# A change to a kernel

A Trainium2 kernel in Tile for eight cores. Each change is traced through the code before it is run; then its result is given, and at the end why.

## The inputs

From the reference program:

~~~python
D_MODEL = 1024
BATCH = 1
SEQ = 512
DEPTH = 2
HEAD_DIM = 64
MIX_WIDTH = D_MODEL
FOURIER_WIDTH = MIX_WIDTH // 2
N_HEADS = (MIX_WIDTH - FOURIER_WIDTH) // HEAD_DIM
N_KV_HEADS = 2
KV_GROUP = N_HEADS // N_KV_HEADS
WINDOW = 128
BLOCK = 128
ROPE_THETA = 10000.0
D_FF = 2816
CONV_WIDTH = 3
EPS = 1e-6
Q_COLS = N_HEADS * HEAD_DIM
KV_COLS = N_KV_HEADS * HEAD_DIM
IN_COLS = FOURIER_WIDTH + Q_COLS + 2 * KV_COLS
kernel_name = "hybrid_fourier_swa_convffn_encoder"
_drawn_inputs = setup_float32
def setup_float32(seed: int = 0) -> dict:
    key = jax.random.key(0)
    ks = jax.random.split(key, 16)
    f32 = jnp.float32
    res_scale = (2.0 * DEPTH) ** -0.5
    def nrm(k, shape, scale):
        return jax.random.normal(k, shape, f32) * scale
    return {
        "x": nrm(ks[0], (BATCH, SEQ, D_MODEL), 1.0),
        "norm1": 1.0 + nrm(ks[1], (DEPTH, D_MODEL), 0.02),
        "w_in": nrm(ks[2], (DEPTH, D_MODEL, IN_COLS), D_MODEL ** -0.5),
        "w_fourier": nrm(ks[3], (DEPTH, FOURIER_WIDTH, FOURIER_WIDTH), FOURIER_WIDTH ** -0.5),
        "b_fourier": nrm(ks[4], (DEPTH, FOURIER_WIDTH), 0.02),
        "q_norm": 1.0 + nrm(ks[5], (DEPTH, HEAD_DIM), 0.02),
        "k_norm": 1.0 + nrm(ks[6], (DEPTH, HEAD_DIM), 0.02),
        "sink": nrm(ks[7], (DEPTH, N_HEADS), 0.5),
        "g_fourier_out": 1.0 + nrm(ks[8], (DEPTH, FOURIER_WIDTH), 0.02),
        "g_attn_out": 1.0 + nrm(ks[9], (DEPTH, Q_COLS), 0.02),
        "w_o": nrm(ks[10], (DEPTH, MIX_WIDTH, D_MODEL), MIX_WIDTH ** -0.5 * res_scale),
        "norm2": 1.0 + nrm(ks[11], (DEPTH, D_MODEL), 0.02),
        "w_up": nrm(ks[12], (DEPTH, D_MODEL, 2 * D_FF), D_MODEL ** -0.5),
        "conv_w": nrm(ks[13], (DEPTH, CONV_WIDTH, 2 * D_FF), CONV_WIDTH ** -0.5),
        "conv_b": nrm(ks[14], (DEPTH, 2 * D_FF), 0.02),
        "w_down": nrm(ks[15], (DEPTH, D_FF, D_MODEL), D_FF ** -0.5 * res_scale),
    }
def setup_float32(seed=0):
    import zlib
    import numpy as np
    out = dict(_drawn_inputs(seed))
    spreads = {}
    factors = {'norm1': 3.169,
     'b_fourier': 3.3,
     'q_norm': 6.724,
     'k_norm': 7.362,
     'sink': 8.0,
     'g_fourier_out': 6.714,
     'g_attn_out': 5.834,
     'norm2': 5.515,
     'conv_b': 5.217}
    for name, (base, spread) in spreads.items():
        noise = np.random.default_rng([zlib.crc32(name.encode()), seed]).standard_normal(out[name].shape)
        drawn = base * np.exp(spread * noise) if base else spread * noise
        out[name] = __import__('jax').numpy.asarray(drawn.astype(out[name].dtype))
    for name, factor in factors.items():
        out[name] = (out[name] * factor).astype(out[name].dtype)
    return out
def setup_inputs():
    return {k: jnp.asarray(v).astype(jnp.bfloat16) for k, v in setup_float32(0).items()}
~~~

## The kernel

This version passes the check below.

~~~python
import numpy as np
import ml_dtypes
import concourse.bass as bass
from concourse import mybir
from concourse.libnrt import PhysicalAddress
from concourse.replica_groups import get_dma_mask_from_physical, logical_to_physical_core_id
BF = mybir.dt.bfloat16
HF = mybir.dt.float16
F32 = mybir.dt.float32
I32 = mybir.dt.int32
ACTF = mybir.ActivationFunctionType
ALU = mybir.AluOpType
ALL = ("core_a", "core_b", "hbm")
GROUPS = [list(range(8))]
NEG = -60000.0
CQ = 2.0 ** -20 / 1e-6
HS = (slice(0, 64), slice(64, 128))
def input_shard_spec():
    return {"w_down": (None, ALL, None), "x": (None, ALL, None)}
def _tok(r, f):
    return 64 * r + f
def _consts():
    bf = ml_dtypes.bfloat16
    n = 512
    own = np.array([[_tok(r, f) for f in range(64)] for r in range(8)])
    gtok = np.array([[[_tok(r, 4 * p + g) for g in range(4)] for p in range(16)] for r in range(8)]).reshape(128, 4)
    idx = np.arange(n)
    ang = 2.0 * np.pi * ((idx[:, None] * idx[None, :]) % n) / n
    C = np.cos(ang) / np.sqrt(n)
    S = np.sin(ang) / np.sqrt(n)
    dft = np.stack([C, -S], 0)[:, 0:128].reshape(2, 128, 128, 4).transpose(1, 3, 0, 2).copy()
    dft[:, 1] *= -1.0
    seq = np.zeros((8, 128, 4, 2, 64), np.float32)
    for r in range(8):
        seq[r, :, :, 0, :] = C[gtok][:, :, own[r]]
        seq[r, :, :, 1, :] = S[gtok][:, :, own[r]]
    d = 64
    inv = 1.0 / (10000.0 ** (np.arange(0, d, 2, dtype=np.float32) / d))
    a = own[:, None, :].astype(np.float32) * inv[None, :, None]
    cos = np.cos(a)
    sin = np.sin(a)
    cos64 = np.concatenate([cos, cos], 1)
    sin64 = np.concatenate([-sin, sin], 1)
    rope = np.stack([np.concatenate([cos64, cos64], 1), np.concatenate([sin64, sin64], 1)], 2)
    natural = own.reshape(-1)
    maskT = np.where(np.abs(own[:, :, None] - natural[None, None, :]) <= 128, 0.0, NEG)
    seld = np.zeros((128, 112), np.float32)
    for p in range(128):
        seld[p, 48 + p % 16] = 1.0
    return {
        "seld": seld.astype(bf),
        "dft": dft.reshape(128, -1).astype(np.float16),
        "seq": seq.reshape(8 * 128, 512).astype(np.float16),
        "rope": rope.reshape(8 * 128, 128).astype(np.float32),
        "maskT": maskT.reshape(8 * 64, 512).astype(np.float16),
    }
def kernel(tc, ins, outs):
    nc = tc.nc
    K = {k: nc.inline_tensor(v, name="cst_" + k) for k, v in _consts().items()}
    out = outs[0]
    from contextlib import ExitStack
    with ExitStack() as st:
        cp = st.enter_context(tc.sbuf_pool(name="const", bufs=1))
        wp = st.enter_context(tc.sbuf_pool(name="wts", bufs=1))
        ap = st.enter_context(tc.sbuf_pool(name="act", bufs=1))
        tp = st.enter_context(tc.sbuf_pool(name="tmp", bufs=1))
        tq = st.enter_context(tc.sbuf_pool(name="tmp2", bufs=2))
        pools = {t: st.enter_context(tc.psum_pool(name="ps" + t, bufs=n)) for t, n in (("a", 2), ("t", 4), ("b", 1), ("s", 1))}
        def ct(shape, dt, name):
            return cp.tile(shape, dt, name=name)
        dma = nc.sync.dma_start
        eye = ct([128, 128], BF, "eye")
        nc.gpsimd.memset(eye[:], 1.0)
        nc.gpsimd.affine_select(out=eye[:], in_=eye[:], compare_op=ALU.is_equal, fill=0.0, base=0,
                                pattern=[[-1, 128]], channel_multiplier=1)
        eye = eye[:]
        mats = ct([128, 4, 128], BF, "mats")
        perm, blk64, dupm, swpm = [mats[:, i, :] for i in range(4)]
        ev = eye.rearrange("p (a b c) -> p a b c", a=2, b=2)
        pv4 = perm.rearrange("p (a b c) -> p a b c", a=2, b=2)
        for b_ in range(2):
            nc.gpsimd.tensor_copy(pv4[:, :, b_], ev[:, :, 1 - b_])
        nc.gpsimd.tensor_copy(dupm.rearrange("p (a b) -> p a b", a=2), eye[:, 0:64].unsqueeze(1).to_broadcast([128, 2, 64]))
        nc.gpsimd.tensor_copy(swpm.rearrange("p (a b) -> p a b", a=2), perm[:, 0:64].unsqueeze(1).to_broadcast([128, 2, 64]))
        nc.vector.memset(blk64, 0.0)
        for o in (slice(0, 64), slice(64, 128)):
            nc.vector.memset(blk64[o, o], 1.0 / 64)
        selw = ct([128, 136], HF, "selw")
        nc.vector.memset(selw[:], 0.0)
        for i2 in range(2):
            nc.vector.memset(selw[64 * i2:64 * i2 + 64, 8 + i2:9 + i2], 1.0 / 64)
        bck = ct([128, 4, 128], HF, "bck")
        nc.vector.memset(bck[:], 0.0)
        cmat = ct([128, 5, 128], BF, "cmat")
        one1k, one512, c30, epsm, epsq = [cmat[:, i, :] for i in range(5)]
        hi = float(ml_dtypes.bfloat16(1e-6))
        for ap_, v in ((one1k, 1.0 / 1024), (epsm, 0.0), (epsm[0:1], hi), (epsm[32:33], 1e-6 - hi),
                       (one512, 1.0 / 512), (c30, 2.0 ** -30), (epsq, 0.0), (epsq[0:1], hi * 2.0 ** -20),
                       (epsq[32:33], (1e-6 - hi) * 2.0 ** -20)):
            nc.vector.memset(ap_, v)
        prowq = ct([4, 64], BF, "prowq")
        prow1 = ct([16, 128], BF, "prow1")
        nc.scalar.dma_start(out=prow1[:], in_=ins["norm1"][:, :].rearrange("l (k p) -> (l k) p", p=128))
        xr = ct([64, 1024], BF, "xr")
        dma(out=xr[:], in_=ins["x"][0])
        prow2 = ct([16, 128], BF, "prow2")
        upad = [ct([128, 514], HF, f"upad{i}") for i in range(2)]
        for u_ in upad:
            nc.vector.memset(u_[:], 0.0)
        prow = ct([128, 128], BF, "prow")
        nc.gpsimd.memset(prow[:], 0.0)
        W = [{}, {}]
        for l in range(2):
            W[l]["up"] = wp.tile([128, 8, 2, 352], BF, name=f"wup{l}")
            W[l]["dn"] = wp.tile([128, 3, 1024], BF, name=f"wdn{l}")
        def load_in(l, parts, us=(0, 4)):
            wi = ins["w_in"][l].rearrange("(k p) c -> p k c", p=128)
            res = []
            for nm in parts:
                lo, n = {"kv": (1024, 256), "u": (0, 512), "q": (512, 512)}[nm]
                if nm not in W[l]:
                    W[l][nm] = wp.tile([128, 8, n], BF, name="w" + nm)
                d = 8 if nm == "kv" else 4
                for c in (0,) if nm == "kv" else us:
                    res.append(dma(out=W[l][nm][:, c:c + d, :], in_=wi[:, c:c + d, lo:lo + n]))
            return res
        bfp = [ct([128, 512], BF, f"bfp{l}") for l in range(2)]
        for l in range(2):
            nc.gpsimd.memset(bfp[l][:], 0.0)
        def load_f(l):
            W[l]["f"] = wp.tile([128, 4, 512], BF, name="wf")
            return [dma(out=W[l]["f"][:, m:m + 2], in_=ins["w_fourier"][l].rearrange("(p m) c -> p m c", m=4)[:, m:m + 2])
                    for m in (0, 2)] + [dma(out=bfp[l][0:1, :], in_=ins["b_fourier"][l:l + 1, :])]
        def load_oa(l, hhs=(0, 1)):
            if "oa" not in W[l]:
                W[l]["oa"] = wp.tile([128, 4, 1024], BF, name="woa")
            return [dma(out=W[l]["oa"][64 * hh:64 * hh + 64],
                        in_=ins["w_o"][l, 512 + 256 * hh:768 + 256 * hh, :].rearrange("(i d) c -> d i c", d=64))
                    for hh in hhs]
        def load_of(l, es=(0, 1)):
            if "of" not in W[l]:
                W[l]["of"] = wp.tile([128, 4, 1024], BF, name="wof")
            return [dma(out=W[l]["of"][:, :, 512 * e:512 * e + 512],
                        in_=ins["w_o"][l, 0:512, 512 * e:512 * e + 512].rearrange("(k p) c -> p k c", p=128)) for e in es]
        def load_up(l, gvs=(0, 1), ks_=((0, 8),)):
            wu_ = ins["w_up"][l].rearrange("(k p) f -> p k f", p=128)
            return [dma(out=W[l]["up"][:, k0:k1, gv, :], in_=wu_[:, k0:k1, bass.ds(pid * 352 + 2816 * gv, 352)])
                    for gv in gvs for k0, k1 in ks_]
        def load_dn(l):
            wd_ = ins["w_down"][l]
            return [dma(out=W[l]["dn"][:, 0:2, :], in_=wd_[0:256, :].rearrange("(j p) c -> p j c", p=128)),
                    dma(out=W[l]["dn"][0:96, 2, :], in_=wd_[256:352, :])]
        load_in(0, ["kv"])
        load_in(0, ["q"], (0,))
        dma(out=prowq[0:2, :], in_=ins["q_norm"][:, :])
        dma(out=prowq[2:4, :], in_=ins["k_norm"][:, :])
        sinkb = ct([128, 16], BF, "sinkb")
        sk = ins["sink"].tensor if hasattr(ins["sink"], "tensor") else ins["sink"]
        dma(out=sinkb[:], in_=bass.AP(tensor=sk, offset=0, ap=[[0, 128], [1, 16]]))
        pid = nc.sync.partition_id()
        rope = ct([128, 2, 64], F32, "rope")
        dma(out=rope[:].rearrange("p a b -> p (a b)"), in_=K["rope"][bass.ds(pid * 128, 128), :])
        load_in(0, ["q"], (4,))
        seq = ct([128, 2, 576], HF, "seq")
        kkt = ct([128, 2, 2, 512], HF, "kkt")
        kk = [[kkt[:, l, hh, :] for hh in range(2)] for l in range(2)]
        qq = ct([128, 2, 4, 64], HF, "qq")
        def load_mask(l):
            return [dma(out=kkt[o, l, hh, :], in_=K["maskT"][bass.ds(pid * 64, 64), :])
                    for hh, o in ((0, slice(64, 128)), (1, slice(0, 64)))]
        load_in(0, ["u"])
        load_mask(0)
        dft = ct([128, 4, 2, 128], HF, "dft")
        crow = ct([8, 2, 352], BF, "crow")
        def load_dft():
            r = [dma(out=seq[:, 0, 0:512], in_=K["seq"][bass.ds(pid * 128, 128), :])]
            r += [dma(out=dft[:].rearrange("p a b c -> p (a b c)"), in_=K["dft"][:, :])]
            return r + load_f(0)
        seld = ct([128, 112], BF, "seld")
        eyef = ct([128, 128], F32, "eyef")
        def load_rows():
            d_ = dma
            d_(out=prow[32:40, :], in_=ins["g_fourier_out"][:, :].rearrange("l (k p) -> (l k) p", p=128))
            for hh in range(2):
                d_(out=prow[40:48, 64 * hh:64 * hh + 64],
                   in_=ins["g_attn_out"][:, 256 * hh:256 * hh + 256].rearrange("l (i d) -> l i d", d=64))
            d_(out=prow2[:], in_=ins["norm2"][:, :].rearrange("l (k p) -> (l k) p", p=128))
        def load_rest():
            r = []
            r.append(dma(out=crow[0:6], in_=ins["conv_w"][:, :, :].rearrange("l t (g c) -> (l t) g c", g=2)[:, :, bass.ds(pid * 352, 352)]))
            r.append(dma(out=crow[6:8], in_=ins["conv_b"][:, :].rearrange("l (g c) -> l g c", g=2)[:, :, bass.ds(pid * 352, 352)]))
            return r + load_oa(0) + load_of(0) + load_up(0, (0,))
        ones64 = ct([128, 64], BF, "ones64")
        nc.vector.memset(ones64[:], 1.0)
        dum = ct([128, 4], F32, "dum")
        selb_eye = ct([128, 128], HF, "eyh")
        def psum(shape, dt=F32, tag="a"):
            return pools[tag].tile(shape, dt, name="p" + tag, tag=tag)
        def warm(n, tag="t"):
            pw = psum([128, 512], F32, tag)
            for _ in range(n):
                nc.tensor.matmul(pw[:], eye, mats[:, 0:4, :], start=True, stop=True)
        def gate(d, on=None):
            tc.add_manual_dep(d.ins, (on or cc.last_trigger).ins.name,
                              mybir.DependencyInfo(mybir.DependencyClass.Sync, mybir.DependencyReason.DATA),
                              reason="bulk load after the send")
        def chain(ops):
            for a_, b_ in zip(ops, ops[1:]):
                tc.add_manual_dep(b_.ins, a_.ins.name, mybir.DependencyInfo(
                    mybir.DependencyClass.NoSync, mybir.DependencyReason.SCHED_ONLY), reason="order")
        st.enter_context(tc.manual_schedule(engines={mybir.EngineType.PE, mybir.EngineType.Activation, mybir.EngineType.Pool}))
        nc.scalar.activation(dum[:, 2:3], ones64[:, 0:1], ACTF.Abs_reciprocal_sqrt)
        xT = ap.tile([128, 8, 64], F32, name="xT0")
        xps = []
        for e in (1, 0):
            pt = psum([128, 4, 64], BF)
            for k in range(4):
                nc.tensor.transpose(pt[:, k, :], xr[:, 512 * e + 128 * k:512 * e + 128 * k + 128], eye[0:64, 0:64])
            xps.insert(0, pt)
        for e in range(2):
            nc.vector.tensor_copy(xT[:, 4 * e:4 * e + 4], xps[e][:])
        pn_ = psum([128, 16], BF, "s")
        nc.tensor.transpose(pn_[:], prow1[:], eye[0:16, 0:16])
        par1 = ct([128, 16], F32, "par1")
        nc.vector.tensor_copy(par1[:], pn_[:])
        warm(2)
        nc.gpsimd.tensor_copy(bck[0:8].rearrange("p j (h c) -> p (j h) c", h=2),
                              eye[0:8, 0:8].unsqueeze(2).to_broadcast([8, 8, 64]))
        sinkf = ct([128, 8], F32, "sinkf")
        nsink = ct([128, 8], F32, "nsink")
        par = ct([128, 128], F32, "par")
        cpar = ct([128, 6, 8], F32, "cpar")
        ctab = ct([128, 2, 2, 2, 64], F32, "ctab")
        def params_qk(mid):
            parq = ct([64, 4], BF, "parq")
            pp_ = psum([64, 4], BF, "t")
            nc.tensor.transpose(pp_[:], prowq[:], eye[0:4, 0:4])
            nc.vector.tensor_copy(parq[:], pp_[:])
            mid()
            pq_ = psum([128, 2, 4], F32, "t")
            for a_ in range(2):
                nc.tensor.matmul(pq_[:, a_, :], (dupm, swpm)[a_][0:64, :], parq[:], start=True, stop=True)
            gq = ct([128, 2, 4], F32, "gq")
            nc.vector.tensor_copy(gq[:], pq_[:])
            for l in range(2):
                for qi in (1, 0):
                    for cs in range(2):
                        nc.gpsimd.tensor_scalar(ctab[:, l, qi, cs, :], rope[:, cs, :],
                                                gq[:, cs, 2 * qi + l:2 * qi + l + 1],
                                                (0.125 if qi == 0 else 1.0) * (CQ ** 0.5 if l else 1.0), ALU.mult, ALU.mult)
        def params_sink():
            for i2 in range(2):
                hs = slice(64 * i2, 64 * i2 + 64)
                src = sinkb[hs].rearrange("p (c i) -> p i c", i=2)[:, i2]
                nc.gpsimd.tensor_copy(sinkf[hs], src)
                nc.gpsimd.tensor_scalar(nsink[hs], src, -1.0, None, ALU.mult)
        def params_rest():
            pp_ = psum([128, 128], BF, "t")
            nc.tensor.transpose(pp_[:], prow[:], eye)
            nc.vector.tensor_copy(par[:], pp_[:])
        par2 = ct([128, 16], F32, "par2")
        def params_norm2():
            pp_ = psum([128, 16], BF, "t")
            nc.tensor.transpose(pp_[:], prow2[:], eye[0:16, 0:16])
            nc.vector.tensor_copy(par2[:], pp_[:])
        def params_conv():
            pc_ = psum([128, 6, 8], BF, "t")
            for gv in range(2):
                for j in range(3):
                    sz = 128 if j < 2 else 96
                    nc.tensor.transpose(pc_[0:sz, 3 * gv + j, :], crow[:, gv, 128 * j:128 * j + sz], eye[0:8, 0:8])
            cv_, pv_ = [t_[:].rearrange("p (g j) c -> p g j c", g=2) for t_ in (cpar, pc_)]
            nc.scalar.copy(cv_[:, :, 0:2], pv_[:, :, 0:2])
            nc.scalar.copy(cv_[0:96, :, 2], pv_[0:96, :, 2])
        def newton(pss, out_dt, name):
            v = tp.tile([128, 64], F32, name="nv_" + name)
            y = tp.tile([128, 64], F32, name="ny_" + name)
            z = tp.tile([128, 64], out_dt, name="nz_" + name)
            t = tp.tile([128, 64], F32, name="nt_" + name)
            V = nc.vector
            V.tensor_scalar(y[:].bitcast(I32), pss.bitcast(I32), -0.5, 1597463007.0, ALU.mult, ALU.add)
            for it in range(2):
                V.tensor_tensor(t[:], y[:], y[:], ALU.mult)
                V.scalar_tensor_tensor(t[:], t[:], -0.5, pss, ALU.mult, ALU.mult)
                V.scalar_tensor_tensor((z if it else y)[:], t[:], 1.5, y[:], ALU.add, ALU.mult)
            return z
        def root(pss, out_dt, name):
            z = tp.tile([128, 64], out_dt, name="rz_" + name)
            nc.scalar.activation(z[:], pss, ACTF.Abs_reciprocal_sqrt)
            return z
        def norm(src, nk, ones, g, hname, rs_fn=root, nwarm=0, after=None, each=None, parts=None, pre=None, mid=None, psq=None, first=None, nsum=1):
            sq = tp.tile([128, nk, 64], BF, name="sq" + str(nk))
            xg = tp.tile([128, nk, 64], F32, name="xg" + str(nk))
            pss = psum([128, 2, 64], F32, "s")
            nc.tensor.matmul(pss[:, 0:nsum], epsm, ones64[:].unsqueeze(1).to_broadcast([128, nsum, 64]), start=True, stop=False)
            pre2 = pss[:, 1]
            pss = pss[:, 0]
            parts = parts or ([(0, 4)] if nk == 4 else [(0, 4), (4, 8)])
            for k0, k1 in parts:
                sl, hk = slice(k0, k1), k1 - k0
                nc.scalar.activation(sq[:, sl], psq[:] if psq and k0 else src[:, sl], ACTF.Square)
                xo_ = (nc.gpsimd if nk == 8 and not (psq and k0 == 0) else nc.vector).tensor_tensor(
                    xg[:, sl], src[:, sl], g[:, sl].unsqueeze(2).to_broadcast([128, hk, 64]), ALU.mult)
                if first:
                    chain([first, xo_])
                for k in range(k0, k1):
                    nc.tensor.matmul(pss, ones, sq[:, k, :], start=False, stop=(nsum == 1 and k1 == parts[-1][1] and k == k1 - 1))
            if pre:
                pre()
                pre(pre2)
            if mid:
                mid()
            if nwarm:
                warm(nwarm)
            rs = rs_fn(pss, F32, "n")
            if after:
                after()
            h = ap.tile([128, nk, 64], HF, name=hname)
            hk = nk // 2
            for e in range(2):
                sl = slice(hk * e, hk * e + hk)
                nc.vector.tensor_tensor(h[:, sl], xg[:, sl], rs[:].unsqueeze(1).to_broadcast([128, hk, 64]), ALU.mult)
                if each:
                    each(e, h[:, sl])
            return h
        def dummy(f, col):
            nc.scalar.activation(dum[:, col:col + 1], ones64[:, 0:1], f)
        uvs = [ap.tile([128, 321], BF, name=f"uvs{l}") for l in range(2)]
        uvg = [ap.tile([128, 2, 4, 328], BF, name=f"uvg{l}") for l in range(2)]
        ks = [ap.tile([128, 64], HF, name=f"ks{l}") for l in range(2)]
        hg = [ap.tile([128, 4096], BF, name=f"hg{l}") for l in range(2)]
        def hgp(l, k0, n):
            return hg[l][:, 512 * k0:512 * k0 + 512 * n].rearrange("p (r k f) -> p r k f", r=8, k=n)
        rsg = [ap.tile([128, 8, 64], F32, name=f"rsg{l}") for l in range(2)]
        dp = [ap.tile([128, 2048], BF, name=f"dp{e}") for e in range(2)]
        dg = [ap.tile([128, 2, 2048], BF, name=f"dg{l}") for l in range(2)]
        og = [dg[0][0:64].rearrange("p e c -> p (e c)"), hg[0][0:64]]
        oq = [o[:, 2048 * i:2048 * i + 2048].rearrange("p (r c) -> p r c", r=8) for o in og for i in range(2)]
        shared = [t for l in range(2) for t in (uvg[l][:], kk[l][0][0:64], kk[l][1][64:128], hg[l][:], rsg[l][:], dg[l][:])]
        cc = st.enter_context(tc.collective(replica_groups=GROUPS, shared_outs=shared, sems=25))
        semi = iter(cc.sems)
        def bcast(dst, src, prev=None, hold=False, **kw):
            s, inc, dsts = prev or (next(semi), 0, [])
            inc += cc.remote_dma_broadcast_einops(dst, src, remote_sem=s, **kw)
            dsts = dsts + [dst]
            if not hold:
                cc.wait_inc(s, inc, acquire=dsts)
            return s, inc, dsts
        def split(src):
            xs = [tp.tile([128, 8, 64], BF, name=f"uc{i}") for i in range(2)]
            nc.gpsimd.tensor_copy(xs[0][:], src[:])
            nc.gpsimd.tensor_tensor(xs[1][:], src[:], xs[0][:], ALU.subtract)
            return xs
        for l in range(2):
            w = W[l]
            nc.gpsimd.memset(uvs[l][:, 64:65], 1.0)
            if l == 0:
                h = norm(xT[:], 8, one1k, par1[:, 0:8], "h1", nwarm=2, parts=[(4, 8), (0, 4)], psq=xps[1])
            else:
                h = ap.tile([128, 8, 64], BF, name="h1b")
                sq1 = tp.tile([128, 8, 64], BF, name="sq8")
                dv = []
                for px, sl in pxs:
                    dv.append(nc.vector.tensor_tensor(h[:, sl], px[:], par1[:, 8 + sl.start:8 + sl.stop].unsqueeze(2)
                                            .to_broadcast(list(px[:].shape)), ALU.mult))
                    nc.scalar.activation(sq1[:, sl], px[:], ACTF.Square)
                rsc = tp.tile([128, 1], F32, name="rsc")
                def rms1():
                    psc = psum([128, 1], F32, "s")
                    for hs in HS:
                        nc.tensor.matmul(psc[hs], ones64[:], epsm[:, 0:1], start=True, stop=False)
                    for k in range(8):
                        for hs in HS:
                            nc.tensor.matmul(psc[hs], sq1[:, k, :], one1k[:, 0:1], start=False, stop=(k == 7))
                    nc.scalar.activation(rsc[:], psc[:], ACTF.Abs_reciprocal_sqrt)
            def tok_copy(dst, src):
                if l == 0:
                    return nc.scalar.copy(dst, src)
                return nc.scalar.activation(dst, src, ACTF.Copy, scale=rsc[:])
            sqi, qkss = {}, []
            def eps_sum(tag="s"):
                pss = psum([128, 64], F32, tag)
                nc.tensor.matmul(pss[:], (epsm, epsq)[l], ones64[:], start=True, stop=False)
                for k in range(8 * l):
                    nc.tensor.matmul(pss[:], c30, sq1[:, k, :], start=False, stop=False)
                qkss.append(pss[:])
            def rotate(psx, n, qi, sumw):
                kb = tp.tile([128, n, 64], HF, name=f"kb{n}")
                sq = tp.tile([128, n, 64], (HF, BF)[l], name=f"sqk{n}")
                nc.scalar.copy(kb[:], psx[:])
                nc.scalar.activation(sq[:], psx[:], ACTF.Square, scale=CQ ** 0.5 if l else 1.0)
                t1 = tp.tile([128, n, 64], F32, name=f"t1_{n}")
                t2 = tp.tile([128, n, 64], F32, name=f"t2_{n}")
                cb = [ctab[:, l, qi, cs, :].unsqueeze(1).to_broadcast([128, n, 64]) for cs in range(2)]
                nc.vector.tensor_tensor(t1[:], kb[:], cb[0], ALU.mult)
                def sums():
                    prot = psum([128, n, 64], F32, "t")
                    nc.tensor.matmul(prot[:].rearrange("p a b -> p (a b)"), perm, kb[:].rearrange("p a b -> p (a b)"),
                                     start=True, stop=True)
                    pss = qkss.pop(0)
                    for i in range(n):
                        nc.tensor.matmul(pss, sumw(i), sq[:, i, :], start=False, stop=(i == n - 1))
                    nc.vector.tensor_tensor(t2[:], prot[:], cb[1], ALU.mult)
                    nc.vector.tensor_tensor(t1[:], t1[:], t2[:], ALU.add)
                    return pss
                return t1, sums
            psk = psum([128, 1, 64])
            for k in range(8):
                nc.tensor.matmul(psk[:, 0, :], w["kv"][:, k, 0:128], h[:, k, :], start=(k == 0), stop=(k == 7))
            psv = psum([128, 64], F32, "bt"[l])
            if l:
                eps_sum()
            def v_proj():
                for k in range(8):
                    for hh, hs in enumerate(HS):
                        nc.tensor.matmul(psv[hs], h[:, k, :], w["kv"][:, k, 128 + 64 * hh:192 + 64 * hh],
                                         start=(k == 0), stop=(k == 7))
            if l == 0:
                for hh, o in ((0, slice(64, 128)), (1, slice(0, 64))):
                    nc.gpsimd.tensor_scalar(qq[o, hh], eye[o, o].unsqueeze(1).to_broadcast([64, 4, 64]), -NEG, None, ALU.mult)
                nc.gpsimd.tensor_copy(eyef[:], eye)
                params_qk(v_proj)
            tk, ksums = rotate(psk, 1, 1, lambda i: blk64)
            if l:
                for px, sl in pxs:
                    dv.append(nc.vector.tensor_copy(xT[:, sl], px[:]))
                chain(dv)
                xsp = split(xT)
            def k_chain():
                pssk = ksums()
                rk = root(pssk, F32, "k")
                sqi["k"] = nc.vector.tensor_tensor(ks[l][:], tk[:, 0, :], rk[:], ALU.mult)
                bk = None
                for hh in range(2):
                    hs = slice(64 * hh, 64 * hh + 64)
                    bk = bcast(kk[l][hh][hs, :].rearrange("p (r f) -> p r f", r=8), ks[l][hs, :], prev=bk, hold=(hh == 0),
                               repeat="R p f -> S p R f")
            def q_proj(mid=None):
                psq = psum([128, 4, 64])
                for i in range(4):
                    if i == 2 and mid:
                        mid()
                    for hh in range(2):
                        c0 = 256 * hh + 64 * i
                        for k in range(8):
                            nc.tensor.matmul(psq[64 * hh:64 * hh + 64, i, :], w["q"][:, k, c0:c0 + 64],
                                             h[:, k, :], start=(k == 0), stop=(k == 7))
                return rotate(psq, 4, 0, lambda i: selw[:, 8 - 2 * i:136 - 2 * i])
            def q_sums(qsums, dummy_=True):
                pssq = qsums()
                rq = root(pssq, HF, "q")
                if dummy_:
                    dummy(ACTF.Exp, 3)
                return rq
            def q_out(tq_, rq):
                pbk = psum([128, 4, 64], F32, "t")
                for i in range(4):
                    nc.tensor.matmul(pbk[:, i, :], bck[:, i, :], rq[:], start=True, stop=True)
                for hh in range(2):
                    hs = slice(64 * hh, 64 * hh + 64)
                    nc.vector.tensor_tensor(qq[hs, hh], tq_[hs], pbk[hs], ALU.mult)
            ui = []
            def u_proj(mid=None):
                psu = psum([128, 2, 128], F32, "b")
                for k in range(8):
                    if k == 4 and mid:
                        mid()
                    for e, hs in enumerate(HS):
                        wu = w["ub"][:, k, 256 * e:256 * e + 256] if l else \
                            w["u"][:, k, :].rearrange("p (a b c) -> p b a c", a=2, b=2)[:, e]
                        nc.tensor.matmul(psu[hs], h[:, k, :], wu, start=(k == 0), stop=(k == 7))
                if l:
                    tok_copy(uvs[l][:, 65:321], psu[:].rearrange("p a b -> p (a b)"))
                    dummy(ACTF.Exp, 3)
                else:
                    uc = tp.tile([128, 2, 128], F32, name="uc0")
                    nc.scalar.copy(uc[:], psu[:])
                    nc.gpsimd.tensor_tensor(uvs[l][:, 65:193], uc[:, 0], uc[:, 1], ALU.add)
                    ui.append(nc.gpsimd.tensor_tensor(uvs[l][:, 193:321], uc[:, 0], uc[:, 1], ALU.subtract))
                for e, hs in enumerate(HS):
                    bcast(uvg[l][:, e, :, 0:321], uvs[l][hs], repeat="R (p g) c -> S (R p) g c", sizes={"g": 4})
            if l == 0:
                eps_sum()
                k_chain()
                params_sink()
                nc.gpsimd.tensor_copy(selb_eye[:], eye)
                tok_copy(uvs[l][:, 0:64], psv[:])
                for d in load_dft():
                    gate(d, sqi["k"])
                load_rows()
                warm(2)
                tq_, qsums = q_proj()
                warm(1)
                eps_sum()
                rq = q_sums(qsums)
                warm(1)
                q_out(tq_, rq)
                u_proj()
            else:
                v_proj()
                k_chain()
                for d in load_of(1, (0,)):
                    gate(d, sqi["k"])
                tq_, qsums = q_proj()
                def q_mid():
                    eps_sum("t")
                    rqs.append(q_sums(qsums, dummy_=False))
                    rms1()
                    tok_copy(uvs[l][:, 0:64], psv[:])
                rqs = []
                u_proj(q_mid)
                q_out(tq_, rqs[0])
            def dft_seq(e):
                if e == 0:
                    psz.extend(psum([128, 2, 128], F32, t_) for t_ in "bs")
                for c, uses in list(enumerate((((0, 0), (2, 0)), ((1, 2), (3, 0)), ((0, 0), (2, 2)), ((1, 1), (3, 1)))))[2 * e:2 * e + 2]:
                    for g in range(4):
                        tabs = (seq[:, 0, 128 * g:128 * g + 128], seq[:, :, 128 * g + 64:128 * g + 128],
                                seq[:, 1, 64 + 128 * g:192 + 128 * g])
                        for m, t_ in uses:
                            nc.tensor.matmul(psz[m // 2][:, m % 2, :], uvg[l][:, e, g, 65 + 128 * (c - 2 * e):193 + 128 * (c - 2 * e)], tabs[t_],
                                             start=(c == 0 and g == 0 and m % 2 == 0), stop=(c == 3 and g == 3 and m % 2 == 1))
                if e:
                    for i in range(2):
                        z_ = (nc.vector.tensor_copy if i == 0 else nc.scalar.copy)(zt[:, 2 * i:2 * i + 2], psz[i][:])
            psz = []
            zt = tp.tile([128, 4, 128], HF, name="zt")
            def dft_feat():
                psf = psum([128, 4, 64], F32, "b")
                for m in range(4):
                    for cs in range(2):
                        nc.tensor.matmul(psf[:, m, :], dft[:, m, cs, :], zt[:, m, 64 * cs:64 * cs + 64],
                                         start=(cs == 0), stop=(cs == 1))
                fb = tp.tile([128, 4, 64], HF, name="fb")
                nc.vector.tensor_copy(fb[:], psf[:])
                return fb
            mx = tp.tile([128, 4], F32, name="mx")
            mf = tp.tile([128, 4], F32, name="mf")
            es = tp.tile([128, 4], F32, name="es")
            ps_ = tp.tile([128, 4], F32, name="psum_")
            den = tp.tile([128, 4], F32, name="den")
            pS, P, PT, nm = [], [], [], []
            def scores(ix):
                hh, p = ix // 2, ix % 2
                pS.append(psum([128, 512], F32, "aatt"[ix]))
                nc.tensor.matmul(pS[ix][:], qq[:, hh, 2 * p:2 * p + 2, :], kk[l][hh], start=True, stop=True)
                cs_ = slice(ix, ix + 1)
                nm.append([nc.vector.tensor_reduce(mx[:, cs_], pS[ix][:], mybir.AxisListType.X, ALU.max),
                           nc.vector.scalar_tensor_tensor(mf[:, cs_], mx[:, cs_], -1.0, nsink[:, 4 * l + ix:4 * l + ix + 1],
                                                          ALU.mult, ALU.min)])
            def expo(ix):
                P.append(tp.tile([128, 512], BF, name=f"P{ix}"))
                nc.scalar.activation(P[ix][:], pS[ix][:], ACTF.Exp, bias=mf[:, ix:ix + 1], accum_out=ps_[:, ix:ix + 1])
            def turn(ix):
                pt_ = psum([128, 4, 128], BF, "t")
                for g in range(4):
                    nc.tensor.transpose(pt_[:, g, :], P[ix][:].rearrange("p (q g) -> p g q", g=4)[:, g], eye)
                PT.append(tp.tile([128, 4, 128], BF, name=f"PT{ix}"))
                (nc.scalar.copy if ix == 3 - l else nc.vector.tensor_copy)(PT[ix][:], pt_[:])
            for ix in range(4):
                scores(ix)
            if l == 1:
                for d in load_of(1, (1,)) + load_up(1, (0,), ((4, 8),)) + load_up(1, (1,)) + load_dn(1):
                    gate(d)
            if l == 0:
                for d in load_rest():
                    gate(d, ui[0])
                nc.scalar.activation(seq[:, 1, 64:576], seq[:, 0, 0:512], ACTF.Copy, scale=-1.0)
            chain([nm[0][0], nm[0][1], nm[1][0], nm[1][1], nm[2][0], nm[2][1], nm[3][0], nm[3][1]])
            if l == 0:
                warm(5)
            else:
                dft_seq(0)
            for ix in range(4):
                expo(ix)
            nc.vector.tensor_tensor(es[:], sinkf[:, 4 * l:4 * l + 4], mf[:], ALU.add)
            def sink():
                nc.vector.tensor_tensor(den[:], ps_[:], es[:], ALU.add)
                nc.vector.reciprocal(den[:], den[:])
            if l == 0:
                nc.scalar.activation(es[:], es[:], ACTF.Exp)
                sink()
            turn(0)
            if l == 0:
                dft_seq(0)
                turn(1)
            dft_seq(1)
            for ix in range(2 - l, 4):
                turn(ix)
            if l:
                nc.scalar.activation(es[:], es[:], ACTF.Exp)
            dummy(ACTF.Abs_reciprocal_sqrt, 2)
            fb = dft_feat()
            if l:
                sink()
            if l == 0:
                params_rest()
                params_norm2()
            psf_ = {}
            for k0 in (0, 4):
                psf_[k0] = psum([128, 4, 64], F32, "t")
            def residual(k0):
                k1, pso = k0 + 4, psf_[k0]
                if l == 0:
                    for k in range(k0, k1):
                        nc.tensor.matmul(pso[:, k - k0, :], xr[:, 128 * k:128 * k + 128], eye[0:64, 0:64],
                                         start=(k == k0), stop=False)
                else:
                    for i, xp in enumerate(xsp):
                        nc.tensor.matmul(pso[:], eye, xp[:, k0:k1], start=(i == 0), stop=False)
            pY = psum([128, 2, 2, 65], F32, "a")
            for hh in range(2):
                for p in range(2):
                    for g in range(4):
                        nc.tensor.matmul(pY[:, p, hh, :], PT[2 * hh + p][:, g, :],
                                         uvg[l][:, hh, g, 0:65],
                                         start=(g == 0 and hh == 0 and p == 0),
                                         stop=(g == 3 and hh == 1 and p == 1))
            residual(0)
            psy = psum([128, 4, 64], F32, "b")
            for m in range(4):
                nc.tensor.matmul(psy[:, m, :], bfp[l][:, 128 * m:128 * m + 128], ones64[:], start=True, stop=False)
                for c in range(4):
                    nc.tensor.matmul(psy[:, m, :], w["f"][:, c, 128 * m:128 * m + 128], fb[:, c, :],
                                     start=False, stop=(c == 3))
            yq = tp.tile([128, 2, 2, 64], HF, name="yq")
            nc.vector.tensor_tensor(yq[:], pY[:, :, :, 0:64], den[:].rearrange("q (hh p) -> q p hh", p=2).unsqueeze(3).to_broadcast([128, 2, 2, 64]), ALU.mult)
            yas = []
            for c in range(2):
                ya = psum([128, 4, 64], HF, "t")
                for p in range(2):
                    nc.tensor.transpose(ya[:, 2 * p:2 * p + 2, :].rearrange("p a b -> p (a b)"),
                                        yq[:, p].rearrange("q h d -> q (h d)"), selb_eye[:])
                yas.append(ya)
            residual(4)
            yan = ap.tile([128, 4, 64], HF, name="yan")
            yo = nc.vector.tensor_tensor(yan[:], yas[1][:], par[:, 40 + 4 * l:44 + 4 * l].unsqueeze(2).to_broadcast([128, 4, 64]),
                                    ALU.mult)
            sqa = tp.tile([128, 4, 64], BF, name="sqa")
            sa = []
            def attn_sq(pss=None):
                if pss is None:
                    nc.scalar.activation(sqa[:], yas[0][:], ACTF.Square)
                    return
                sa.append(pss)
                for k in range(4):
                    nc.tensor.matmul(pss, one512, sqa[:, k, :], start=False, stop=(k == 3))
            yfn = norm(psy[:], 4, one512, par[:, 32 + 4 * l:36 + 4 * l], "yfn", pre=attn_sq, first=yo, nsum=2)
            ra = root(sa[0], F32, "a")
            x2 = ap.tile([128, 8, 64], F32, name="x2")
            ta = tp.tile([128, 8, 64], F32, name="ta")
            psa = []
            for e in range(2):
                pso = psum([128, 4, 64], F32, "a")
                for m in range(4):
                    for c in range(4):
                        m0 = 512 * e + 128 * m
                        nc.tensor.matmul(pso[:, m, :], w["oa"][:, c, m0:m0 + 128], yan[:, c, :],
                                         start=(c == 0), stop=(c == 3))
                psa.append(pso)
            for e in range(2):
                sl = slice(4 * e, 4 * e + 4)
                nc.vector.tensor_tensor(ta[:, sl], psa[e][:], ra[:].unsqueeze(1).to_broadcast([128, 4, 64]), ALU.mult)
            sq2 = tp.tile([128, 8, 64], BF, name="sq8")
            hx = ap.tile([128, 8, 64], BF, name="hx")
            pss2 = psum([128, 64], F32, "s")
            g2 = par2[:, 8 * l:8 * l + 8]
            dv = []
            for e in range(2):
                sl = slice(4 * e, 4 * e + 4)
                pso = psf_[4 * e]
                for m in range(4):
                    for c in range(4):
                        m0 = 512 * e + 128 * m
                        nc.tensor.matmul(pso[:, m, :], w["of"][:, c, m0:m0 + 128], yfn[:, c, :],
                                         start=False, stop=(c == 3 and m == 3))
                dv.append(nc.vector.tensor_tensor(x2[:, sl], ta[:, sl], pso[:], ALU.add))
                for k0, n in (((0, 2), (2, 2)), ((4, 4),))[e]:
                    sk_ = slice(k0, k0 + n)
                    dv.append(nc.vector.tensor_tensor(hx[:, sk_], x2[:, sk_], g2[:, sk_].unsqueeze(2).to_broadcast([128, n, 64]),
                                                      ALU.mult))
                    bcast(hgp(l, k0, n), hx[:, sk_], repeat="R p k f -> S p R k f")
                if l == 0 and e == 0:
                    gate(load_up(0, (1,), ((0, 4),))[0], dv[-1])
                nc.scalar.activation(sq2[:, sl], x2[:, sl], ACTF.Square)
            chain(dv)
            nc.tensor.matmul(pss2[:], epsm, ones64[:], start=True, stop=False)
            for k in range(8):
                nc.tensor.matmul(pss2[:], one1k, sq2[:, k, :], start=False, stop=(k == 7))
            rs2 = tp.tile([128, 64], F32, name="rs2")
            rso = nc.scalar.activation(rs2[:], pss2[:], ACTF.Abs_reciprocal_sqrt)
            if l == 0:
                gate(load_up(0, (1,), ((4, 8),))[0], rso)
            bcast(rsg[l][:], rs2[:], repeat="R p f -> S p R f")
            if l == 0:
                x2s = split(x2)
            dummy(ACTF.Silu, 0)
            if l == 0:
                params_conv()
            if l == 0:
                for d in load_dn(0) + [dma(out=seld[:], in_=K["seld"][:, :])] + load_in(1, ["kv", "q", "u"]) + load_mask(1) + load_f(1) + load_up(1, (0,), ((0, 4),)):
                    gate(d)
            tiles = [(0, 0), (1, 0), (2, 0), (0, 1), (1, 1), (2, 1)]
            pu = {}
            def up(ti, k0, n):
                j, gv = tiles[ti]
                sz = 128 if j < 2 else 96
                if k0 == 0:
                    pu[ti] = psum([128, 512], F32, "t")
                for k in range(k0, k0 + n):
                    c0, w_ = (0, 2) if k < 2 else (2, 2) if k < 4 else (4, 4)
                    nc.tensor.matmul(pu[ti][0:sz, :], w["up"][:, k, gv, 128 * j:128 * j + sz], hgp(l, c0, w_)[:, :, k - c0],
                                     start=(k == 0), stop=(k == 7))
            acts, cvs = [], {}
            dvo, fin = {}, []
            def conv(ti):
                j, gv = tiles[ti]
                sz = 128 if j < 2 else 96
                cp_ = cpar[0:sz, 3 * gv + j, :]
                ctap = [cp_[:, 3 * l + t:3 * l + t + 1] for t in range(3)]
                u = upad[ti % 2][0:sz]
                t = (tq.tile([128, 512], HF, name="cv1") if gv else tp.tile([128, 512], HF, name=("PT2", "PT3", "cv0")[j]))[0:sz]
                ta_, tb_ = [tp.tile([128, 512], HF, name=n_ + str(ti % 2))[0:sz] for n_ in ("P", "PT")]
                V = nc.vector
                dvo["u", ti] = V.tensor_tensor(u[:, 1:513], pu[ti][0:sz], rsg[l][0:sz].rearrange("p r f -> p (r f)"), ALU.mult)
                nc.scalar.activation(t, u[:, 1:513], ACTF.Identity, bias=cp_[:, 6 + l:7 + l], scale=ctap[1])
                if ti in (0, 1, 3):
                    nc.scalar.activation(ta_, u[:, 0:512], ACTF.Copy, scale=ctap[0])
                else:
                    dvo["a", ti] = V.tensor_scalar(ta_, u[:, 0:512], ctap[0], None, ALU.mult)
                dvo["b", ti] = V.tensor_scalar(tb_, u[:, 2:514], ctap[2], None, ALU.mult)
                if ti < 5:
                    nc.gpsimd.tensor_tensor(ta_, ta_, tb_, ALU.add)
                def finish():
                    if ti == 5:
                        at = tp.tile([128, 512], BF, name=f"at{j}")
                        hv = [slice(0, 256), slice(256, 512)]
                        for i in range(2):
                            dvo["sS"[i], ti] = V.tensor_tensor(ta_[:, hv[i]], ta_[:, hv[i]], tb_[:, hv[i]], ALU.add)
                        for i in range(2):
                            dvo["tT"[i], ti] = V.tensor_tensor(t[:, hv[i]], t[:, hv[i]], ta_[:, hv[i]], ALU.add)
                        for i in range(2):
                            av = [at[0:sz].rearrange("p (t r a) -> p r t a", t=4, r=8)[:, 4 * i:4 * i + 4]] + \
                                [a_.rearrange("p (r t a) -> p r t a", t=4, r=8)[:, 4 * i:4 * i + 4] for a_ in (cvs[j], t)]
                            dvo["mM"[i], ti] = V.tensor_tensor(*av, ALU.mult)
                        acts.append(at)
                        return
                    dvo["t", ti] = V.tensor_tensor(t, t, ta_, ALU.add)
                    if gv == 0:
                        cvs[j] = t
                        return
                    at = tp.tile([128, 512], BF, name=f"at{j}")
                    av = [at[0:sz], cvs[j], t]
                    av = [av[0].rearrange("p (t r a) -> p r t a", t=4, r=8)] + \
                        [a_.rearrange("p (r t a) -> p r t a", t=4, r=8) for a_ in av[1:]]
                    sqi['am'] = dvo["m", ti] = V.tensor_tensor(*av, ALU.mult)
                    acts.append(at)
                fin.append(finish)
                for _ in range((0, 0, 1, 1, 2, 2)[ti]):
                    fin.pop(0)()
                if 2 <= ti < 5:
                    nc.scalar.activation(cvs[ti - 2], cvs[ti - 2], ACTF.Silu)
            for k0 in (0, 2):
                for ti in range(3):
                    up(ti, k0, 2)
            for ti in range(6):
                if ti >= 3:
                    up(ti, 0, 4)
                up(ti, 4, 4)
                conv(ti)
            chain([dvo[n_[0], int(n_[1])] for n_ in "u0 b0 u1 b1 u2 t0 b2 a2 u3 t1 b3 t2 u4 b4 a4 t3 m3 u5 t4 b5 m4 a5 s5 S5 t5 T5 m5 M5".split()])
            dummy(ACTF.Abs_reciprocal_sqrt, 2)
            pds = {}
            def down(m, js):
                if js[0] == 0:
                    pds[m] = psum([128, 2, 256], F32, "aabstttt"[m])
                for j in js:
                    sz = 128 if j < 2 else 96
                    for i in range(2):
                        t0, d0 = 128 * (2 * (m % 2) + i), 256 * (m // 2)
                        nc.tensor.matmul(pds[m][:, i], acts[j][0:sz, t0:t0 + 128], w["dn"][0:sz, j, d0:d0 + 256],
                                         start=(j == 0 and i == 0), stop=(j == 2 and i == 1))
            if l == 0:
                W[1]["ub"] = wp.tile([128, 8, 512], HF, name="wub")
                def butterfly(eng, e, i, after=None):
                    o_ = eng.tensor_tensor(W[1]["ub"][:, :, 256 * e + 128 * i:256 * e + 128 * i + 128],
                                           W[1]["u"][:, :, 128 * e:128 * e + 128],
                                           W[1]["u"][:, :, 256 + 128 * e:384 + 128 * e], (ALU.add, ALU.subtract)[i])
                    if after:
                        gate(o_, after)
                butterfly(nc.gpsimd, 0, 0)
            def evac(m):
                dst = dp[m // 4][:, 512 * (m % 4):512 * (m % 4) + 512]
                return (nc.vector.tensor_copy if m % 2 and m < 7 else nc.scalar.copy)(dst, pds[m][:].rearrange("p a b -> p (a b)"))
            for j in range(2):
                for m in range(7 - j):
                    down(m, (j,))
            held = None
            for m in range(8):
                down(m, (2,) if m < 6 else (1, 2) if m < 7 else (0, 1, 2))
                last = evac(m)
                if m % 2 or m == 0:
                    e = m // 4
                    cs_ = slice(512 * (m % 4) - 512 * (m > 1), 512 * (m % 4) + 512)
                    held = bcast(dg[l][:, e, cs_], dp[e][:, cs_], prev=held if m == 1 or (l == 0 and m == 3) else None,
                                 hold=(m == 0 or (l == 0 and m == 1)), rearrange="R (S a) c -> S (R a) c", sizes={"a": 16})
            if l == 0:
                for d in load_oa(1):
                    gate(d)
                butterfly(nc.vector, 0, 1, last)
                butterfly(nc.vector, 1, 0, last)
                butterfly(nc.gpsimd, 1, 1, last)
            if l:
                x2t = w["ub"][:].rearrange("p k c -> p (k c)").bitcast(F32)[:, 0:512].rearrange("p (e c) -> p e c", e=2)
                for e in range(2):
                    pt_ = psum([128, 256], F32, "a")
                    for i, hs in enumerate(HS):
                        for k in range(2):
                            nc.tensor.transpose(pt_[hs, 128 * k:128 * k + 128], x2[:, 4 * e + 2 * i + k, :], eyef[:])
                    nc.scalar.copy(x2t[:, e], pt_[:])
            if l == 0:
                xT = ap.tile([128, 8, 64], F32, name="xT1")
                pxs = []
                for k0, k1 in ((0, 4), (4, 6), (6, 8)):
                    px = psum([128, k1 - k0, 64], F32, "t" if k0 else "b")
                    for i, xp in enumerate(x2s):
                        nc.tensor.matmul(px[:], eye, xp[:, k0:k1], start=(i == 0), stop=False)
                    pxs.append((px, slice(k0, k1)))
                warm(2)
                for px, sl in pxs:
                    k0, k1 = sl.start, sl.stop
                    e, n = k0 // 4, k1 - k0
                    for t in range(4):
                        for k in range(n):
                            c0 = 1024 * ((k0 + k) % 4 // 2) + 256 * t + 128 * (k % 2)
                            nc.tensor.matmul(px[:, k, :], dg[l][:, e, c0:c0 + 128], seld[:, 48 - 16 * t:112 - 16 * t],
                                             start=False, stop=(t == 3 and k == n - 1))
                    if k1 < 8:
                        warm(1)
                continue
            xo = ap.tile([128, 2, 256], BF, name="xo")
            for q in range(4):
                e, hs = q // 2, HS[q % 2]
                px = psum([128, 256], F32, "aabs"[q])
                for t in range(4):
                    c0 = 1024 * (q % 2) + 256 * t
                    nc.tensor.matmul(px[hs], seld[:, 48 - 16 * t:112 - 16 * t], dg[l][:, e, c0:c0 + 256],
                                     start=(t == 0), stop=(t == 3))
                nc.vector.tensor_tensor(xo[hs, e], x2t[hs, e], px[hs], ALU.add)
                if q == 1:
                    nc.sync.dma_start(out=out[0, 0:64, 0:512].rearrange("r (i c) -> i r c", i=2), in_=xo[:, 0])
            osem = [next(semi) for _ in range(4)]
            for arm in tc.SwitchCoreId([mybir.EngineType.Pool]):
                rank = arm.logical % 8
                chip = [logical_to_physical_core_id(arm.logical - rank + r_, arm.node_id_4) for r_ in range(8)]
                masks = [get_dma_mask_from_physical(c_, chip[0]) for c_ in chip]
                to = PhysicalAddress.from_phys(chip[0], node_id=arm.node_id_4)
                for i in range(4):
                    cc.remote_dma(oq[i][:, rank, :], xo[HS[i % 2], i // 2], remote_sem=osem[i], pid=to.pnc,
                                  routing_id=to.rid, dma_engine_mask=masks[rank])
                if rank == 0:
                    for i in range(4):
                        cc.wait_inc(osem[i], sum(bin(m_).count("1") for m_ in masks), acquire=[oq[i]])
            for i in range(4):
                o = 1 - i // 2
                nc.sync.dma_start(out=out[0, 64 * o:512, 256 * i:256 * i + 256].rearrange("(r f) c -> f r c", f=64), in_=oq[i][:, o:8])
~~~

## The check

Each version is built for the chip and then run in the instruction-level simulator with its race detector on. The run must end, and the outputs must be finite and agree with the reference within bounds. A version can fail by a data race, a semaphore race, a deadlock, NaN or inf, wrong values, a read of memory that it has not written, or a refusal by the build. The simulator fills memory that was never written with NaN and refuses most reads of bytes that still belong to an earlier tile. Tile gives a tile its slot at its first write; tiles of one tag take their slots in the order in which the code first writes them, while other ready work may be reordered; a deadlock over slots is found when the kernel is built.

## Change 1, to the kernel above

~~~diff
--- before.py
+++ after.py
@@ -720,7 +720,7 @@
                 ctap = [cp_[:, 3 * l + t:3 * l + t + 1] for t in range(3)]
                 u = upad[ti % 2][0:sz]
                 t = (tq.tile([128, 512], HF, name="cv1") if gv else tp.tile([128, 512], HF, name=("PT2", "PT3", "cv0")[j]))[0:sz]
-                ta_, tb_ = [tp.tile([128, 512], HF, name=n_ + str(ti % 2))[0:sz] for n_ in ("P", "PT")]
+                ta_, tb_ = [tp.tile([128, 512], HF, name=n_ + str(ti % 4))[0:sz] for n_ in ("P", "PT")]
                 V = nc.vector
                 dvo["u", ti] = V.tensor_tensor(u[:, 1:513], pu[ti][0:sz], rsg[l][0:sz].rearrange("p r f -> p (r f)"), ALU.mult)
                 nc.scalar.activation(t, u[:, 1:513], ACTF.Identity, bias=cp_[:, 6 + l:7 + l], scale=ctap[1])
~~~

### Trace

1. The diff has one hunk, inside `conv(ti)`. The names of `ta_` and `tb_` change from `P`/`PT` + `ti % 2` to `P`/`PT` + `ti % 4`. Pool `tp` has `bufs=1`. Shapes stay [128, 512] HF, sliced to `[0:sz]`. No PSUM bank, semaphore or index changes.

2. Names by trip, with `ti` 0..5.
   - `ta_`: P0, P1, P2, P3, P0, P1.
   - `tb_`: PT0, PT1, PT2, PT3, PT0, PT1.
   - `t` for gv 0: `("PT2", "PT3", "cv0")[j]`, so PT2 at ti 0, PT3 at ti 1, cv0 at ti 2. For gv 1 it is `cv1` from `tq`, with two slots.
   
   PT2 is now named by `t` of ti 0 and by `tb_` of ti 2. PT3 is named by `t` of ti 1 and by `tb_` of ti 3.

3. Space: P0..P3 and PT0..PT3 already exist from `expo` and `turn` as 512 two-byte elements, 1024 bytes per partition. The new tiles are also 512 HF, 1024 bytes. No tag grows, and no operand changes engine or memory.

4. Do the new P2 and P3 meet live data? Attention `P[2]` and `P[3]` are last read by the transposes in `turn(2)` and `turn(3)`, which lie well before `conv`. P2 is written by `a2` on Vector; P3 at ti 3 is written by the scalar Copy, since `ti in (0, 1, 3)`. Both tags are free by then, so this part closes.

5. Is PT2 free when ti 2 first writes `tb_`? That write is `dvo["b", 2] = V.tensor_scalar(tb_, u[:, 2:514], ...)`. The earlier holder is `t` of ti 0, first written by the scalar Identity activation in `conv(0)`. Its later accessors are:
   - `t0`, `V.tensor_tensor(t, t, ta_, ALU.add)` in `finish` of ti 0;
   - the Silu on `cvs[0]`, issued in `conv(2)`;
   - `m3`, the product in `finish` of ti 3, which reads `cvs[j]` with j = 0.
   
   The pop counts are (0, 0, 1, 1, 2, 2). Trip 2 pops finish 0, trip 3 pops finish 1, and trip 4 pops finishes 2 and 3. So `m3` is written in trip 4, two trips after `b2`.

6. Does a new tile take the slot early and overwrite `cvs[0]`, giving wrong values? With one slot, the second tile of tag PT2 gets it only after the first is released, and release depends on all accessors, later ones in the code included. The previous `% 2` naming relied on this: `a2` took P0 although `t0`, which reads the old P0, stands after it in the code; the chain put `t0` first. So `b2` waits for `m3` rather than overwriting.

7. Can Vector run `m3` before `b2`? The chain string reads `... u2 t0 b2 a2 u3 t1 b3 t2 u4 b4 a4 t3 m3 ...`. `chain` adds an ordering edge between each neighbouring pair, so `b2` precedes `m3` on Vector through a2, u3, t1, b3, t2, u4, b4, a4 and t3. The slot asks for `m3` before `b2`. The two requirements form a cycle.

8. Would the cycle vanish if only data edges counted? `m3` needs `t3`, which needs the Pool add on P3 and PT3 of ti 3, hence `b3`. `b3` needs PT3, held by `t` of ti 1 until `m4` reads `cvs[1]`. `m4` needs ti 4's values, hence `u4`, which overwrites `upad[0]`; that must follow `b2`, which reads `upad[0]`. `b2` in turn waits for `m3`. The cycle stands without the chain.

9. Tags PT0 and PT1: `tb_` of ti 0 is last read by the Pool add of trip 0, and `tb_` of ti 4 comes later as `b4`. At ti 5, PT1 is wanted by `b5`; its ti 1 holder was consumed by the Pool add of trip 1. P0 for `a4` waits for `t0`, and P1 for `a5` waits for `t1`; both are earlier in the chain. None of these adds a cycle.

10. Weighing: the sole fault is the PT2 slot, met first in layer 0 at `b2`, with PT3 at `b3` as a second instance. It holds on every schedule because the order is fixed by explicit edges and by data. No instruction can release PT2 before `b2`, so the forecast is a deadlock over slots, found when the kernel is built.

Verdict before the run: it deadlocks (chance of passing: 3 in 100).

### Result

The version deadlocked.

~~~text
concourse.bass_interp.DeadlockException: Deadlock detected!
Tile PT2_866 (needed by I-870, InstTensorScalarPtr from kernel.py::731) is waiting for a slot of tag 'PT2' (without tag= or offset=, a tile's tag is its name) of pool 'tmp' (bufs=1); all of that tag's slots are held by PT2_840.
If the tiles on a line above must be live at the same time, raise bufs= for their tag or give some of them another tag.
Core 0, ins I-869, InstTensorScalarPtr from kernel.py::730 deadlocked waiting for instruction I-870, InstTensorScalarPtr from kernel.py::731 to start in instruction I-869
Core 0, ins I-871, InstTensorTensor from kernel.py::733 deadlocked waiting for instruction I-870, InstTensorScalarPtr from kernel.py::731 to complete in instruction I-871
Core 0, ins I-871, InstTensorTensor from kernel.py::733 deadlocked waiting for instruction I-869, InstTensorScalarPtr from kernel.py::730 to complete in instruction I-871
Core 0, ins I-886, InstTensorTensor from kernel.py::725 deadlocked waiting for instruction I-869, InstTensorScalarPtr from kernel.py::730 to start in instruction I-886
Core 0, ins I-887, InstActivation from kernel.py::726 deadlocked waiting for instruction I-886, InstTensorTensor from kernel.py::725 to complete in instruction I-887
Core 0, ins I-888, InstActivation from kernel.py::728 deadlocked waiting for instruction I-886, InstTensorTensor from kernel.py::725 to complete in instruction I-888
Core 0, ins I-888, InstActivation from kernel.py::728 deadlocked waiting for instruction I-887, InstActivation from kernel.py::726 to start in instruction I-888
Core 0, ins I-889, InstTensorScalarPtr from kernel.py::731 deadlocked waiting for instruction I-886, InstTensorTensor from kernel.py::725 to complete in instruction I-889
Core 0, ins I-889, InstTensorScalarPtr from kernel.py::731 deadlocked waiting for instruction I-891, InstTensorTensor from kernel.py::748 to start in instruction I-889
Core 0, ins I-890, InstTensorTensor from kernels/tile_own_ae
~~~

## Trying a fix

Step 7 found it: PT2_866 is `tb_` of ti 2, I-870 on line 731 is `b2`, and holder PT2_840 is `t` of ti 0. `t` needs other slots: `t1_4` and `t2_4`, 1024 bytes each, idle here. This also clears PT3, while both % 4 rotations stay.

~~~diff
--- before.py
+++ after.py
@@ -720,5 +720,5 @@
                 ctap = [cp_[:, 3 * l + t:3 * l + t + 1] for t in range(3)]
                 u = upad[ti % 2][0:sz]
-                t = (tq.tile([128, 512], HF, name="cv1") if gv else tp.tile([128, 512], HF, name=("PT2", "PT3", "cv0")[j]))[0:sz]
+                t = (tq.tile([128, 512], HF, name="cv1") if gv else tp.tile([128, 512], HF, name=("t1_4", "t2_4", "cv0")[j]))[0:sz]
                 ta_, tb_ = [tp.tile([128, 512], HF, name=n_ + str(ti % 4))[0:sz] for n_ in ("P", "PT")]
                 V = nc.vector
~~~

PT2 and PT3 are then held only by the attention tiles, read by the pY matmuls before conv, so b2 and b3 can start. `t1_4` was last read in q_out and `t2_4` in sums; layer 1 takes them again after m3 and m4. Both tags hold 4 x 64 fp32, 1024 bytes, equal to 512 HF, so no space is added. The small remaining risk is an unseen ordering conflict over the new sharing between rotate and conv. Chance of passing: 93 in 100.

The patched version was refused by the build.

~~~text
(Matmult: I-1776)Source Kernel "test_kernel:timed_kernel"File "kernel.py",line 819 [INTERNAL_ERROR] [NCC_IBIR151] PSUM partition on transpose matrix multiplication outputs must be 0, got partition 64 instead! - Please open a support ticket at https:/issues/new. You may also be able to obtain more information using the 'XLA_IR_DEBUG' and 'XLA_HLO_DEBUG' environment variables.
~~~

### A second try, on top of the first

The deadlock no longer appears, so the first fault is gone; the build now refuses another that it hid. NCC_IBIR151 says that a transpose must write from PSUM partition 0 and finds 64. Line 819 is likely the transpose of `x2` under `if l:`: for i = 1, `hs` is slice(64, 128), so `pt_[hs, ...]` starts at 64. Every other transpose writes from 0. Change 1 did not touch this line. The repair here puts the second half at partitions 64 to 127 without a transpose. A plain matmul with the identity on the right does it, as `psv[hs]` is already written. Its bf16 operands come from `split(x2)`, high and low part summed in fp32, so the split must run in layer 1 too.

~~~diff
--- before.py
+++ after.py
@@ -693,6 +693,5 @@
                 gate(load_up(0, (1,), ((4, 8),))[0], rso)
             bcast(rsg[l][:], rs2[:], repeat="R p f -> S p R f")
-            if l == 0:
-                x2s = split(x2)
+            x2s = split(x2)
             dummy(ACTF.Silu, 0)
             if l == 0:
@@ -817,5 +816,7 @@
                     for i, hs in enumerate(HS):
                         for k in range(2):
-                            nc.tensor.transpose(pt_[hs, 128 * k:128 * k + 128], x2[:, 4 * e + 2 * i + k, :], eyef[:])
+                            for n_, xp in enumerate(x2s):
+                                nc.tensor.matmul(pt_[hs, 128 * k:128 * k + 128], xp[:, 4 * e + 2 * i + k, :], eye,
+                                                 start=(n_ == 0), stop=(n_ == 1))
                     nc.scalar.copy(x2t[:, e], pt_[:])
             if l == 0:
~~~

Plain matmuls replace the refused transposes and give the same 64 x 128 blocks. Each pair opens and closes its group before the next start, so cleared bits harm nothing. The split reuses `uc0` and `uc1` after `residual(4)` has read them, as layer 0 does, and adds no space. Two bf16 parts keep about 16 bits before a bf16 output. The remaining risk is a further refusal behind this one. Chance of passing: 86 in 100.

The patched version passed the check.

The run confirms both patches together for the check. The first patch was also run alone, and the build refused it; the second was not tested without the first. The patched version was not run on a chip. It cures the deadlock and keeps both `% 4` rotations. It gives up the fp32 transpose of `x2`, whose values are now rounded to two bf16 parts, and leaves `eyef` unread. In the second try, "as layer 0 does" is false: there `residual(4)` reads `xr`, not `uc0` or `uc1`.

## Why change 1 failed

With `bufs=1`, a tag's next tile may be written only after its holder's last accessor, so neither an ordering edge nor a data dependence may place that accessor behind the write. In the kernel before the change, `ti % 2` kept `tb_` on `PT0` and `PT1`, away from the long-lived `t`.

The refusal after the first try has its own ground, given by the build's message: as that message puts it, this fp32 transpose of `x2` must write its output from PSUM partition 0. A plain matmul with the identity on the right may write from partition 64, as `psv[hs]` does.

The same transpose stands in the kernel that is said to pass, and the first try changed only SBUF tile names. That the deadlock hid this fault is therefore not shown, and nor is why the line was let through before.

On a chip. The build stops while the instructions are being ordered, so no program exists and nothing reaches a chip.

The trace in hindsight. Steps 5 and 7 decided the case, and both hold by the code and the message. Step 8's cycle without the chain also holds by the code, through `m3`, `b3`, `m4`, `u4` and `upad[0]`, but that variant was not run. The second instance in step 10, `PT3` at `b3`, follows from the code; the printed message has no `PT3` slot line. The patched version has neither instance, since `t` no longer takes `PT2` or `PT3`. It keeps every `ti % 4` name, so its pass bears out steps 4 and 9 on the `P`, `PT0` and `PT1` tags. The trace did not look at the transpose of `x2`, which the change leaves as it was.

To carry over. When a change renames tiles in a one-slot pool, list every other tile that takes the same tag, find the last accessor of each tile that holds the slot earlier, and check that no path of ordering edges, data edges or waits for other tags' slots places that accessor after the next tile's first write.
